# A change to a kernel

A Trainium2 kernel in raw Bass. Each change is traced through the code before it is run; then its result is given, and at the end why.

## The inputs

From the reference program:

~~~python
D_MODEL = 1024
BATCH = 1
SEQ = 512
DEPTH = 1
CHUNK = 64
EPS = 1e-6
RWKV_HEAD = 64
RWKV_HEADS = 8
RWKV_WIDTH = RWKV_HEADS * RWKV_HEAD
DECAY_LORA = 64
ICLR_LORA = 64
GATE_LORA = 128
GN_EPS = 64e-5
MLSTM_HEADS = 4
MLSTM_DK = 64
MLSTM_DV = 128
MLSTM_QK = MLSTM_HEADS * MLSTM_DK
MLSTM_WIDTH = MLSTM_HEADS * MLSTM_DV
CONV_WIDTH = 4
GATE_SOFTCAP = 15.0
MIX_WIDTH = RWKV_WIDTH + MLSTM_WIDTH
RWKV_COLS = 3 * RWKV_WIDTH + DECAY_LORA + ICLR_LORA + GATE_LORA
MLSTM_COLS = 2 * MLSTM_QK + 2 * MLSTM_WIDTH + 2 * MLSTM_HEADS
IN_COLS = RWKV_COLS + MLSTM_COLS
N_GROUPS = 4
EXPERTS_PER_GROUP = 8
N_EXPERTS = N_GROUPS * EXPERTS_PER_GROUP
TOP_K = 2
D_EXPERT = 256
D_CONV = D_MODEL
CONV_WIDTH_2 = 31
SSM_EXPAND = 2
D_INNER = SSM_EXPAND * D_MODEL
HEAD_DIM = 64
N_SSM_HEADS = D_INNER // HEAD_DIM
D_STATE = 128
SSM_CONV_WIDTH = 4
D_XBC = D_INNER + 2 * N_GROUPS * D_STATE
D_FF = ((8 * D_MODEL // 3 + 255) // 256) * 256
NORM_EPS = 1e-6
LN_EPS = 1e-5
def setup_inputs(seed=0):
    out = dict(first_inputs(seed))
    for name, value in second_inputs(seed + 1).items():
        if name != "x":
            out[name + "_2"] = value
    return out
def setup_inputs(seed=0):
    import zlib
    import numpy as np
    out = dict(_drawn_inputs(seed))
    spreads = {}
    factors = {'ada_b': 4.462,
     'mix_norm_w': 7.935,
     'rwkv_w_up': 22.04,
     'rwkv_k_k': 200.0,
     'rwkv_k_a': 4.494,
     'rwkv_gn_w': 64.0,
     'rwkv_gn_b': 200.0,
     'mlstm_conv_b': 200.0,
     'mlstm_i_b': 64.0,
     'mlstm_hn_w': 64.0,
     'ffn_norm_w': 31.816,
     'moe_b_group': 64.0,
     'moe_b_router': 64.0,
     'b_ada_mix_2': 5.571,
     'conv_dw_b_2': 8.0,
     'conv_ln_w_2': 3.976,
     'conv_ln_b_2': 35.732,
     'ssm_conv_b_2': 8.0,
     'd_skip_2': 8.0,
     'ssm_norm_w_2': 3.068,
     'b_ada_ffn_2': 4.781,
     'rwkv_w0': 8.0,
     'mlstm_conv_w': 8.0,
     'mlstm_f_b': 8.0}
    for name, (base, spread) in spreads.items():
        noise = np.random.default_rng([zlib.crc32(name.encode()), seed]).standard_normal(out[name].shape)
        drawn = base * np.exp(spread * noise) if base else spread * noise
        out[name] = __import__('jax').numpy.asarray(drawn.astype(out[name].dtype))
    for name, factor in factors.items():
        out[name] = (out[name] * factor).astype(out[name].dtype)
    return out
~~~

## The kernel

This version passes the check below. Parts that the changes do not touch are left out, as marked.

~~~python
from contextlib import ExitStack
import numpy as np
import concourse.bass as bass
from concourse import mybir
ALU = mybir.AluOpType
ACT = mybir.ActivationFunctionType
F32 = mybir.dt.float32
F32R = mybir.dt.float32r
AX = mybir.AxisListType
P = 128
T = 512
D = 1024
KD = D // P
TT = T // P
RING = 6
MORE = 18
UNIT = 8 * P
PAD = 4
TP = T + PAD
RW = 4
R_TILES = 14
M_TILES = 12
C64 = 64
DECAY = float(np.exp(-0.5))
MH = 4
CAP = 15.0
NE = 32
PAIRS = NE // 2
PAIR_UNITS = 12
MOE_FIRST = 34
MOE_UNITS = PAIRS * PAIR_UNITS
CAP_E = 64
NG = 4
EG = 8
F_TILES = 22
TAPS = 31
# ... lines 37 to 48 left out
COL, NCOL = {}, 0
for _name, _n in COLUMNS:
    COL[_name] = NCOL
# ... lines 52 to 63 left out
SMA, NSMA = {}, 0
# ... lines 65 to 67 left out
MODS = 96
MOD_EARLY = 16
MOD_ARENA = 32
# ... lines 71 to 76 stand in the diff
    "moe_w0": ("v_turned", 4),
    "dt_done": ("moe_w0", 256),
    "moe_w1": ("gate_cols_done", 1),
# ... lines 80 to 111 left out
    "exp_acs": ("r_lora", 2),
    "group_square": ("rate", 4),
    "group_mean": ("r_a", 4),
# ... lines 115 to 120 stand in the diff
    "y_last": ("m_proj", 12),
    "bonus_b": ("r_proj", 14),
    "c_3_landed": ("columns_landed", 16),
    "mod_landed_out": ("consts_landed", 16),
# ... lines 125 to 181 left out
    "h_tok": ("gn_std", 4),
    "logits": ("w_t", 4),
    "group_arg": ("bv", 8),
# ... lines 185 to 190 stand in the diff
    "ffn_hi": ("ssm_hi", 16),
    "ffn_lo": ("ssm_lo", 16),
    "x_kept": ("h_stored0", 32),
# ... lines 194 to 212 left out
class Steps:
    def __init__(self, engine, semaphore):
        self.engine, self.semaphore, self.count = engine, semaphore, 0
    def mark(self, instruction):
        instruction.then_inc(self.semaphore, 1)
        self.count += 1
    def wait(self):
        self.engine.wait_ge(self.semaphore, self.count)
def two_block_program(nc, x_d, w_d, mod_w_d, c_d, col_d, con_d, sma_d, lora_d, combine_d, h_d, y_d, table_d, x_kept_d, out_d):
    with ExitStack() as ctx:
        signals = {}
        def S(name):
            while name in GOES_ON:
                name = GOES_ON[name][0]
            if name not in signals:
                signals[name] = ctx.enter_context(nc.semaphore(name))
            return signals[name]
        def at_count(name, n):
            semaphore = S(name)
            while name in GOES_ON:
                name, before = GOES_ON[name]
                n = n + before
            return semaphore, n
# ... lines 236 to 239 left out
        def halves(name, over, offset, *shape):
            return nc.alloc_sbuf_tensor_at(name, [P, *shape], F32R, offset=base[over] + 4 * offset)
        ring = sb("ring", [P, RING, UNIT])
        xT = sb("xT", [P, KD, T])
        hT = sb("hT", [P, KD, T])
        col = sb("col", [P, NCOL])
        con = sb("con", [P, NCON])
        sma = sb("sma", [P, NSMA])
        mod = sb("mod", [P, 96])
        late = sb("late", [P, 3, D])
        rstd = sb("rstd", [P, 2, T])
        gain = sb("gain", [P, 8])
# ... lines 252 to 256 left out
        AW = 29920
        arena = sb("arena", [P, AW])
        bank = [ctx.enter_context(nc.psum_tensor(f"bank{b}", [P, T], F32)) for b in range(8)]
        def area(offset, *shape):
            n = int(np.prod(shape))
            assert offset + n <= AW, (offset, n)
            v = arena[:, offset:offset + n]
            if len(shape) == 2:
                v = v.rearrange("p (a b) -> p a b", a=shape[0])
            if len(shape) == 3:
                v = v.rearrange("p (a b c) -> p a b c", a=shape[0], b=shape[1])
            return v
        def column(name, i=0, rows=P):
            return col[0:rows, COL[name] + i:COL[name] + i + 1]
        def constant(name, i=0, n=P, rows=P):
            return con[0:rows, CON[name] + i * n:CON[name] + i * n + n]
        def row_to_all(row, rows, lo=0):
# ... lines 274 to 278 left out
        ident, ones, head_ones = constant("ident"), constant("ones"), constant("head_ones")
# ... lines 280 to 282 left out
        silu_c = late[:, 0, :]
        LATE_SLOTS = [(0, late[:, 1, :], 128), (1, late[:, 2, :], 256), ("_a", arena[:, 0:D], 0), ("_b", arena[:, D:2 * D], 0)]
        OUT_SLOTS = [(0, late[:, 1, :], 224), (1, late[:, 2, :], 352), ("_out", arena[:, 8192:8192 + D], 0)]
        lora_up, g_up = late[:, 1, 0:512], late[:, 1, 512:D]
        router_b = sma[:, SMA["router_b"]:SMA["router_b"] + 36]
        hi_ring_1 = [halves("hi_ring_1a", "arena", 23656, UNIT), halves("hi_ring_1b", "arena", 27752, UNIT)]
        hi_ring_2 = halves("hi_ring_2", "arena", AW - 2 * UNIT, 2, UNIT)
# ... lines 290 to 297 stand in the diff
        ring_r = halves("lo_ring", "ring", 0, RING, UNIT)
        hT_r = halves("h_lo", "hT", 0, KD, T)
        mix_h_hi_r = halves("mix_h_hi", "xT", 0, KD, T)
        dt_lo_r = halves("dt_lo", "sma", SMA["dt"], 8, 32)
        dt_hi_r = ctx.enter_context(nc.sbuf_tensor("dt_hi", [P, 8, 32], F32R))
        m_proj = area(0, M_TILES, TP)
        r_proj = area(6192, R_TILES, TP)
# ... lines 305 to 310 left out
        m_square, m_gain = area(15464, MH, T), area(20584, MH, T)
# ... lines 312 to 315 left out
        m_small = area(29336, 64)
        mod_ring = area(19560, MOD_RING, D)
        y_mlstm = area(2064, 4, T)
        def x_in(t, lo=0, n=T):
            return r_proj[:, t, PAD + lo:PAD + lo + n]
        at = {}
# ... lines 322 to 328 left out
        def m_rows(row, lo=0, n=T):
# ... lines 330 to 578 left out
        silu_c2 = area(5152, D)
# ... lines 580 to 693 left out
            def beside(s):
                if s in (0, 2, 4, 6):
                    pairs("rp", s // 2, r_f)
                elif s >= 8:
                    i = (s - 8) // 4
                    turn(i + 1, (kk, b_in, k_f)[i], s % 4)
# ... lines 700 to 948 left out
                    dve.tensor_tensor(into[0].rearrange("p (h t) -> p h t", h=8), bank[at[(kind, q)]][:, :].rearrange("p (h t) -> p h t", h=8), m, ALU.mult).then_inc(S("pairs"), 1)
                else:
                    dve.tensor_tensor(four(into[0]), out[:, 0, :, :], m, ALU.mult)
                    dve.tensor_tensor(four(into[1]), out[:, 1, :, :], m, ALU.mult).then_inc(S("pairs"), 1)
# ... lines 953 to 1048 left out
        first, second = area(7656, TT, EG), area(7696, TT, EG)
        tiny = area(7736, 12 * TT)
        combine = area(7796, TT, NE)
# ... lines 1052 to 1256 left out
            dve.tensor_tensor(combine[:, :, :], picked[:, :, :], rank[:, :, :], ALU.add).then_inc(S("combine"), 1)
# ... lines 1258 to 1401 left out
        def dve_sparse(dve):
# ... lines 1403 to 1405 left out
            def weigh(p, par, stored):
                weight = table_w[:, 2 * p + 1:2 * p + 2] if isinstance(p, int) else table_w[:, bass.ds(p * 2 + 1, 1)]
# ... lines 1408 to 1453 left out
        SH = 8
        y_ssm = area(0, 16, T)
        conv_sig = area(8192, 2, T)
        conv_y = area(9280, KD, T)
# ... lines 1458 to 1488 left out
        DT, DTW, ACS = range(3)
        def ssm_col(which, tt, g):
            c = (which * TT + tt) * NE + SH * g
            return ssm_cols[:, c:c + SH]
        def channel(g, i):
# ... lines 1494 to 1500 stand in the diff
                    i = u // 2
                    if u % 2 == 0:
                        project(("conv_a", g, i), ("conv_y", 2 * (g * TAPS + TAPS - 1) + i + 1), h_tiles, None, None, 6 + i)
                    else:
                        project(("conv_b", g, i), ("conv_gate", 2 * g + i + 1), h_tiles, None, None)
# ... lines 1506 to 1557 left out
            def diag(g, j):
# ... lines 1559 to 1561 left out
                for tt in range(TT):
                    for o in range(2):
                        h = 2 * j + o
                        last = mm(out[64 * o:64 * o + 64, tt * P:tt * P + P], x_dt[:, tt, h * 64:h * 64 + 64], seg[(2 * n + o) % 4][:, tt * P:tt * P + P])
                        if tt == TT - 1:
# ... lines 1567 to 1580 stand in the diff
            for which, row in ((DT, row_dt), (DTW, row_dtw), (ACS, row_acs)):
                for tt in range(TT):
                    c = (which * TT + tt) * NE
                    mm(out[:, c:c + NE], row[0:NE, tt * P:tt * P + P], ident[0:NE, 0:NE])
            mm(out[:, 3 * P:4 * P], ones[0:NE, :], last_rows[0:NE, :]).then_inc(S("ssm_cols_done"), 1)
# ... lines 1586 to 1663 left out
            for n in range(KD):
                project(("g_ssm", n), ("sig", KD + n + 1), h_tiles, None, None)
                project(("ssm_out", n), ("merge_ssm", n + 1), ssm_tiles, "ssm_lo", list(range(1, 17)) if n == 0 else None)
# ... lines 1667 to 1675 stand in the diff
                    ready[0] += 1
            def after(*key):
                upper_through(at[("unit",) + key] + 1)
                act.wait_ge(*at_count("unit_done", at[("unit",) + key]))
            def gate_b(g, i):
# ... lines 1681 to 1685 left out
                act.activation(conv_sig[:, i, :], bank[at[("conv_b", g, i)]][:, :], ACT.Sigmoid).then_inc(S("conv_gate"), 1)
# ... lines 1687 to 1722 left out
            def decays(g, j):
# ... lines 1724 to 1726 left out
                for o in range(2):
# ... lines 1728 to 1731 left out
                    for tt in range(TT):
                        last = act.activation(seg[m % 4][:, tt * P:tt * P + P], bank[at[("acs", m)]][:, tt * P:tt * P + P], ACT.Exp,
                                              bias=ssm_col(ACS, tt, g)[:, m % SH:m % SH + 1], scale=-1.0)
# ... lines 1735 to 1852 left out
        def dve_mix2(dve, steps, modulate, mod_bias):
# ... lines 1854 to 1874 left out
                            dve.scalar_tensor_tensor(conv_y[:, k, back:T], u[:, 0:T - back], w, conv_y[:, k, back:T], ALU.mult, ALU.add).then_inc(S("conv_y"), 1)
# ... lines 1876 to 1969 left out
            dve.tensor_tensor(row_dtw[0:NE, :], row_tmp[0:NE, :], row_dt[0:NE, :], ALU.mult).then_inc(S("rows"), 1)
# ... lines 1971 to 2062 left out
            dve.wait_ge(*at_count("mod", 5))
            for n in range(KD):
                dve.wait_ge(*at_count("unit_done", at[("unit", "w_out2", n)]))
                dve.scalar_tensor_tensor(xT[:, n, :], bank[at[("w_out2", n)]][:, :], mod[:, G_2 + n:G_2 + n + 1], xT[:, n, :],
                                         ALU.mult, ALU.add).then_inc(S("x_mix2"), 1)
        ffn_act = area(0, F_TILES, T)
        ffn_silu = area(11264, 2, T)
# ... lines 2070 to 2084 stand in the diff
                act.activation(ffn_hi_r[:, n, :], ffn_act[:, n, :], ACT.Copy).then_inc(S("ffn_hi"), 1)
            for n in range(F_TILES):
                act.wait_ge(*at_count("unit_done", at[("unit", "ffn_gate", n)]))
                if n >= 2:
                    act.wait_ge(*at_count("ffn_act", n - 1))
                act.activation(ffn_silu[:, n % 2, :], bank[at[("ffn_gate", n)]][:, :], ACT.Silu).then_inc(S("ffn_silu"), 1)
# ... lines 2091 to 2093 left out
        def dve_ffn2(dve, steps):
            def lower(n):
                dve.wait_ge(*at_count("ffn_hi", n + 1))
                dve.tensor_tensor(ffn_act_r[:, n, :], ffn_act[:, n, :], ffn_hi_r[:, n, :].bitcast(F32), ALU.subtract).then_inc(S("ffn_lo"), 1)
# ... lines 2098 to 2100 left out
                dve.tensor_tensor(ffn_act[:, n, :], ffn_silu[:, n % 2, :], bank[at[("ffn_up", n)]][:, :], ALU.mult).then_inc(S("ffn_act"), 1)
# ... lines 2102 to 2104 left out
            for n in range(KD):
                dve.wait_ge(*at_count("unit_done", at[("unit", "ffn_down", n)]))
                dve.scalar_tensor_tensor(xT[:, n, :], bank[at[("ffn_down", n)]][:, :], mod[:, G_3 + n:G_3 + n + 1], xT[:, n, :],
                                         ALU.mult, ALU.add).then_inc(S("x_ffn2"), 1)
        def act_square(act, name, k):
            act.activation(hT[:, k, :], xT[:, k, :], ACT.Square).then_inc(S(name + "_square"), 1)
        def act_std(act, name):
            act.wait_ge(*at_count(name + "_sum", 1))
            act.activation(rstd[:, 0, :], bank[at[(name, "sum")]][:, :], ACT.Sqrt, bias=column("eps_norm"), scale=1 / D).then_inc(S(name + "_std"), 1)
        def act_shift(act, name, shift):
# ... lines 2115 to 2121 stand in the diff
            dve.wait_ge(*at_count(name + "_std", 1))
            steps.mark(dve.reciprocal(rstd[:, 1, :], rstd[:, 0, :]))
            steps.wait()
            for k in range(KD):
                g = gain[:, k:k + 1] if scale is not None else column(weight, k)
# ... lines 2127 to 2146 stand in the diff
            def lower(u, done):
# ... lines 2148 to 2164 stand in the diff
                hi, w = hi_unit(u), ring[:, u % RING, :]
                pool.tensor_tensor(hi, w, column("zero").broadcast_to([P, UNIT]), ALU.add).then_inc(S("split_hi"), 1)
                pool.wait_ge(*at_count("split_hi", done))
                pool.tensor_tensor(ring_r[:, u % RING, :], w, hi.bitcast(F32), ALU.subtract).then_inc(S("split"), 1)
# ... lines 2169 to 2178 stand in the diff
            pool.wait_ge(*at_count("gates_hi", 1))
            pool.tensor_tensor(gates_lo_r[:, :, :], gates_w, gates_hi_r[:, :, :].bitcast(F32), ALU.subtract).then_inc(S("gates_lo"), 1)
# ... lines 2181 to 2187 stand in the diff
            def mm(out, lhsT, rhs, start=True, stop=True):
                return pe.matmul(out, lhsT, rhs, start=start, stop=stop, skip_group_check=True)
            def flip(out, x):
                return pe.matmul(out, x, ident, start=True, stop=True, is_transpose=True, skip_group_check=True)
            rotation = [8]
            def take(key, freed_by, b=None):
                if b is None:
                    b = turn[0] % rotation[0]
                    turn[0] = (b + 1) % rotation[0]
                if freed[b] is not None:
                    pe.wait_ge(*at_count(*freed[b]))
                freed[b] = freed_by
                at[key] = b
                return bank[b]
            def project_split(key, freed_by, rhs, ready, counts, b=None):
                out = None
                n = len(rhs)
                for u in range(-(-n // 8)):
                    w_hi, w_lo = (w.rearrange("p (k n) -> p k n", k=8) for w in (
                        hi_unit(unit[0]), ring_r[:, unit[0] % RING, :]))
                    unit[0] += 1
                    pe.wait_ge(*at_count("split", unit[0] - unsplit[0]))
                    if out is None:
                        out = take(key, freed_by, b)
                    for k in range(min(8, n - 8 * u)):
                        i = 8 * u + k
                        if counts:
                            pe.wait_ge(*(at_count(ready, counts[i]) if isinstance(counts[i], int) else at_count(*counts[i])))
                        hi, lo = rhs[i]
                        mm(out[:, :], w_hi[:, k, :], hi, i == 0, False)
                        mm(out[:, :], w_lo[:, k, :], hi, False, False)
# ... lines 2219 to 2237 stand in the diff
                for k in range(KD):
                    w_hi, w_lo = (w[:, k, 4 * i:4 * i + 4] for w in (gates_hi_r, gates_lo_r))
                    hi, lo = h_tiles[k]
                    mm(out[0:MH, :], w_hi, hi, k == 0, False)
# ... lines 2242 to 2260 left out
            pe_head_sums(pe, mm, take)
            r_tiles(11, 12, 13)
            pe_rwkv(pe, mm, flip, take)
# ... lines 2264 to 2282 stand in the diff
                if i < MOD_ARENA:
                    slot, into = i % MOD_RING, mod_ring[:, i % MOD_RING, :]
                    if i >= MOD_RING:
                        sp.wait_ge(*at_count("mod_used", i - MOD_RING + 1))
                elif i < MOD_LATE:
                    slot, into = 1, late[:, 2, :]
                    sp.wait_ge(*at_count("mod_used", i))
                elif i < MOD_OUT:
                    slot, into, _ = LATE_SLOTS[(i - MOD_LATE) % 4]
                    sp.wait_ge(*at_count("mod_used", max(MOD_LATE, i - 3)))
                else:
# ... lines 2294 to 2329 stand in the diff
            for i in range(MOD_ARENA + 5, MOD_LATE):
                load_mod(i)
            sp.wait_ge(*at_count("u", 2 * TT))
# ... lines 2333 to 2335 left out
            sp.dma_start(silu_c2, c_d[1:2, :].broadcast_to([P, D])).then_inc(S("c_2_landed"), 16)
            sp.dma_start(x_flat, x_d).then_inc(S("x_landed"), 16)
# ... lines 2338 to 2393 left out
            with sp.Fori(out_units // RING + 9, rounds) as i:
                for u in range(RING):
                    sp.wait_ge(*at_count("unit_done", (i - 1) * RING + u + 1))
                    sp.dma_start(ring[:, u, :], w_d[i * RING + u]).then_inc(S(f"landed{u}"), 16)
            for u in range(total % RING):
                sp.wait_ge(*at_count("unit_done", (rounds - 1) * RING + u + 1))
                sp.dma_start(ring[:, u, :], w_d[rounds * RING + u]).then_inc(S(f"landed{u}"), 16)
            for k in range(KD):
                sp.wait_ge(*at_count("norm_out2_h", k + 1))
                sp.dma_start(out_d[:, k * T:k * T + T], hT[:, k, :]).then_inc(S("stored"), 16)
            sp.wait_ge(*at_count("stored", 16 * KD))
        @block.scalar
        def _(act):
# ... lines 2407 to 2424 stand in the diff
            act.wait_ge(*at_count("pads", 2))
            def r_tile(t):
                if M_TILES + t + 2 < in_units:
                    act_upper(act, M_TILES + t + 2)
                act.wait_ge(*at_count("unit_done", at[("unit", "r", t)]))
                act.activation(x_in(t), bank[at[("r", t)]][:, :], ACT.Copy).then_inc(S("r_proj"), 1)
# ... lines 2431 to 2452 left out
            act_std(act, "norm_ffn")
            act_shift(act, "norm_ffn", SH_F)
            act_moe(act, steps)
            for k in range(KD):
# ... lines 2457 to 2462 stand in the diff
                act_square(act, "norm_mix2", k)
            act_std(act, "norm_mix2")
            act.wait_ge(*at_count("x_kept", 16 * KD))
            act_shift_split(act, "norm_mix2", SH_2, mix_h_hi_r)
# ... lines 2467 to 2473 left out
            for k in range(KD):
                act.wait_ge(*at_count("x_ffn2", k + 1))
                act_square(act, "norm_out2", k)
            act_std(act, "norm_out2")
# ... lines 2478 to 2486 stand in the diff
                        slot, landed, w = i % MOD_RING, 16 * (i // MOD_RING + 1), mod_ring[:, i % MOD_RING, :]
                    elif i < MOD_LATE:
                        slot, landed, w = 1, 16 * (MOD_ARENA // MOD_RING + i - MOD_ARENA + 1), late[:, 2, :]
                    elif i < MOD_OUT:
                        slot, w, before = LATE_SLOTS[(i - MOD_LATE) % 4]
                        landed = before + 16 * ((i - MOD_LATE) // 4 + 1)
                    else:
                        slot, w, before = OUT_SLOTS[(i - MOD_OUT) % 3]
                        landed = before + 16 * ((i - MOD_OUT) // 3 + 1)
# ... lines 2496 to 2513 stand in the diff
            dve_q_head(dve)
            dve_gate_cols(dve)
            dve_shift(dve, 3)
            modulate(MOD_ARENA, MOD_ARENA + 1)
# ... lines 2518 to 2539 left out
            dve.wait_ge(*at_count("x_landed", 32))
            for n in range(KD):
                dve.wait_ge(*at_count("unit_done", at[("unit", "w_out", n)]))
# ... lines 2543 to 2545 left out
            mod_bias(MOD_LATE, MOD_OUT)
            dve.wait_ge(*at_count("mod", 4))
            dve_norm(dve, steps, "norm_ffn", "ffn_norm_w", SC_F)
            dve_moe(dve, steps)
# ... lines 2550 to 2570 stand in the diff
            pool_moe(pool)
            pool.wait_ge(*at_count("smalls_landed", 32))
            pool.tensor_tensor(dt_hi_r[:, :, :], dt_w, column("zero").rearrange("p (a b) -> p a b", a=1).broadcast_to([P, KD, 32]), ALU.add).then_inc(S("dt_hi"), 1)
# ... lines 2574 to 2580 stand in the diff
    kt = k // P
    units = -(-kt // 8)
# ... lines 2583 to 2669 left out
    rows = lambda w: w.reshape(KD, P, -1).transpose(1, 0, 2).reshape(P, -1)
# ... lines 2671 to 2678 left out
def kernel(**inputs):
# ... lines 2680 to 2695 left out
    combine = nc.dram_tensor("combine_dram", (NE, T), F32, kind="Internal").ap()
# ... lines 2697 to 2704 left out
~~~

## The check

Each version is built for the chip and then run in the instruction-level simulator with its race detector on. The run must end, and the outputs must be finite and agree with the reference within bounds. A version can fail by a data race, a semaphore race, a deadlock, NaN or inf, wrong values, a read of memory that it has not written, or a refusal by the build. The simulator fills memory that was never written with NaN and refuses most reads of bytes that still belong to an earlier tile.

## Change 1, to the kernel above

~~~diff
--- before.py
+++ after.py
@@ -71,6 +71,7 @@
 MOD_LATE = 40
 MOD_OUT = 64
 MOD_RING = 4
+FIRST = 6
 SH_M, SC_M, G_M, SH_F, SC_F, G_F = (8 * i for i in range(6))
 SH_2, SC_2, G_2, SH_3, SC_3, G_3 = (48 + 8 * i for i in range(6))
 GOES_ON = {
@@ -115,6 +116,7 @@
     "group_gain": ("m_state", 3),
     "ln_log": ("smalls_landed", 32),
     "later": ("x_landed", 32),
+    "c_2_landed": ("x_landed_b", 16),
     "mod_landed_a": ("pads", 2),
     "mod_landed_b": ("gates_done", 2),
     "gn_scaled": ("gate_bias", 2),
@@ -185,6 +187,8 @@
     "second_arg": ("u", 8),
     "assigned": ("sa", 16),
     "totals": ("r_state_sum", 7),
+    "combine": ("split_first", 6),
+    "table_clear": ("ones", 1),
     "moe_up": ("y_raw", 8),
     "sparse_act": ("gn_centred", 4),
     "norm_ffn2_hi": ("norm_mix2_hi", 8),
@@ -290,8 +294,25 @@
         SPLIT_1 = M_TILES + R_TILES + KD
         IN_UNITS = 14 * NG
         MIX_UNITS = IN_UNITS + 2 * KD
+        MIX_FIRST = MOE_FIRST + MOE_UNITS
+        FFN_FIRST = MIX_FIRST + MIX_UNITS + 4 * KD
+        hi_start_2 = halves("hi_start_2", "arena", 22616, 2, UNIT)
+        hi_late = halves("hi_late", "late", D, UNIT)
+        hi_ffn = [hi_late[:, :], hi_ring_2[:, FFN_FIRST % 2, :], hi_ring_2[:, 1 - FFN_FIRST % 2, :]]
         def hi_unit(u):
-            return hi_ring_1[u % 2][:, :] if u < SPLIT_1 else hi_ring_2[:, u % 2, :]
+            if u < SPLIT_1:
+                return hi_ring_1[u % 2][:, :]
+            if u < MIX_FIRST + 2:
+                return hi_start_2[:, u - MIX_FIRST, :]
+            if u < FFN_FIRST:
+                return hi_ring_2[:, u % 2, :]
+            return hi_ffn[(u - FFN_FIRST) % 3]
+        first_w = area(6192, FIRST, UNIT)
+        first_lo_r = halves("first_lo", "arena", 6192, FIRST, UNIT)
+        first_hi_r = halves("first_hi", "arena", 13416, FIRST, UNIT)
+        early_ones = area(6192 + FIRST * UNIT, P)
+        def mod_column(i):
+            return i if i >= MOD_EARLY else (SC_M if i % 2 == 0 else SH_M) + i // 2
         in_h_hi_r = halves("in_h_hi", "xT", 0, KD, T)
         gates_lo_r = halves("gates_lo", "sma", SMA["gates"], 8, 8)
         gates_hi_r = ctx.enter_context(nc.sbuf_tensor("gates_hi", [P, 8, 8], F32R))
@@ -1494,7 +1515,7 @@
             return 4 * g + i if i < 4 else (16 if i == 4 else 20) + g
         def n_ssm_conv(g, r, tap):
             return 24 * g + 8 * (r // 2) + 2 * tap + r % 2 + 1
-        def pe_mix2(pe, mm, flip, take, project, rotation):
+        def pe_mix2(pe, mm, flip, take, project, project_both, norm_add, rotation):
             h_tiles = [(mix_h_hi_r[:, k, :], hT_r[:, k, :]) for k in range(KD)]
             def unit_in(g, u):
                 if u < 4:
@@ -1567,14 +1588,16 @@
                             last.then_inc(S("y_diag_done"), 1)
             pe.wait_ge(*at_count("dt_lo", 1))
             out = take(("dt",), ("dt_raw", 1))
-            for k in range(KD):
-                pe.wait_ge(*at_count("norm_mix2_h", k + 1))
+            def dt_rows(k):
                 hi, lo = h_tiles[k]
                 mm(out[0:NE, :], dt_hi_r[:, k, :], hi, k == 0, False)
                 mm(out[0:NE, :], dt_lo_r[:, k, :], hi, False, False)
                 last = mm(out[0:NE, :], dt_hi_r[:, k, :], lo, False, k == KD - 1)
-            last.then_inc(S("dt_done"), 1)
-            for u in range(8):
+                if k == KD - 1:
+                    last.then_inc(S("dt_done"), 1)
+            project_both([(("conv_a", 0, 0), ("conv_y", 2 * (TAPS - 1) + 1), 6), (("conv_b", 0, 0), ("conv_gate", 1), None)],
+                         h_tiles, "norm_mix2_h", dt_rows)
+            for u in range(2, 8):
                 unit_in(0, u)
             out = take(("ssm_cols",), ("ssm_cols", 2))
             pe.wait_ge(*at_count("rows", 2))
@@ -1667,9 +1690,14 @@
             merged_tiles = [(merged_hi_r[:, k, :], merged_r[k][:, :]) for k in range(KD)]
             for n in range(KD):
                 project(("w_out2", n), ("x_mix2", n + 1), merged_tiles, "merged_lo", list(range(1, KD + 1)) if n == 0 else None)
+                if n == 0:
+                    out = take(("norm_ffn2", "sum"), ("norm_ffn2_std", 1))
+                else:
+                    norm_add("norm_ffn2", out, n - 1)
+            norm_add("norm_ffn2", out, KD - 1)
         def act_mix2(act, steps):
             first = at["first_split"]
-            ready = [first]
+            ready = [first + 4]
             def upper_through(u):
                 while ready[0] <= min(u, first + MIX_UNITS - 1):
                     act_upper(act, ready[0])
@@ -2070,15 +2098,20 @@
         ffn_act_r = halves("ffn_act_lo", "arena", 0, F_TILES, T)
         ffn_hi_r = halves("ffn_act_hi", "arena", 12288, F_TILES, T)
         ffn_h_hi_r = halves("ffn_h_hi", "arena", 23552, KD, T)
-        def pe_ffn2(pe, mm, take, project):
+        def pe_ffn2(pe, mm, take, project, project_both, norm_add):
             h_tiles = [(ffn_h_hi_r[:, k, :], hT_r[:, k, :]) for k in range(KD)]
-            for n in range(F_TILES):
-                first = list(range(1, KD + 1)) if n == 0 else None
-                project(("ffn_gate", n), ("ffn_silu", n + 1), h_tiles, "norm_ffn2_h", first)
+            project_both([(("ffn_gate", 0), ("ffn_silu", 1), None), (("ffn_up", 0), ("ffn_act", 1), None)], h_tiles, "norm_ffn2_h")
+            for n in range(1, F_TILES):
+                project(("ffn_gate", n), ("ffn_silu", n + 1), h_tiles, None, None)
                 project(("ffn_up", n), ("ffn_act", n + 1), h_tiles, None, None)
             act_tiles = [(ffn_hi_r[:, k, :], ffn_act_r[:, k, :]) for k in range(F_TILES)]
             for n in range(KD):
                 project(("ffn_down", n), ("x_ffn2", n + 1), act_tiles, "ffn_lo", list(range(1, F_TILES + 1)) if n == 0 else None)
+                if n == 0:
+                    out = take(("norm_out2", "sum"), ("norm_out2_std", 1))
+                else:
+                    norm_add("norm_out2", out, n - 1)
+            norm_add("norm_out2", out, KD - 1)
         def act_ffn2(act, steps):
             def upper(n):
                 act.wait_ge(*at_count("ffn_act", n + 1))
@@ -2115,7 +2148,7 @@
             for k in range(KD):
                 act.wait_ge(*at_count(name + "_scaled", k + 1))
                 act.activation(hT[:, k, :], hT[:, k, :], ACT.Identity, bias=mod[:, shift + k:shift + k + 1]).then_inc(S(name + "_h"), 1)
-        def dve_norm(dve, steps, name, weight, scale, in_place=False):
+        def dve_norm(dve, steps, name, weight, scale, in_place=False, between=None):
             if scale is not None:
                 steps.mark(dve.scalar_tensor_tensor(gain[:, :], mod[:, scale:scale + KD], 1.0,
                                                     col[:, COL[weight]:COL[weight] + KD], ALU.add, ALU.mult))
@@ -2127,20 +2160,27 @@
                 dst = xT if in_place else hT
                 dve.scalar_tensor_tensor(dst[:, k, :], xT[:, k, :], g, rstd[:, 1, :], ALU.mult, ALU.mult).then_inc(
                     S(name + ("_scaled" if scale is not None else "_h")), 1)
+                if between is not None and k:
+                    between(k - 1)
+            if between is not None:
+                between(KD - 1)
         def act_shift_split(act, name, shift, upper_r):
             for k in range(KD):
                 act.wait_ge(*at_count(name + "_scaled", k + 1))
                 act.activation(upper_r[:, k, :], hT[:, k, :], ACT.Identity, bias=mod[:, shift + k:shift + k + 1]).then_inc(S(name + "_hi"), 1)
-        def dve_lower(dve, name, shift, upper_r):
-            for k in range(KD):
-                dve.wait_ge(*at_count(name + "_hi", k + 1))
-                dve.scalar_tensor_tensor(hT_r[:, k, :], hT[:, k, :], mod[:, shift + k:shift + k + 1], upper_r[:, k, :].bitcast(F32),
-                                         ALU.add, ALU.subtract).then_inc(S(name + "_h"), 1)
+        def dve_lower(dve, name, shift, upper_r, k):
+            dve.wait_ge(*at_count(name + "_hi", k + 1))
+            dve.scalar_tensor_tensor(hT_r[:, k, :], hT[:, k, :], mod[:, shift + k:shift + k + 1], upper_r[:, k, :].bitcast(F32),
+                                     ALU.add, ALU.subtract).then_inc(S(name + "_h"), 1)
         def n_landed(u):
             return 16 * ((u if u < MOE_FIRST else u - MOE_UNITS) // RING + 1)
         def act_upper(act, u):
+            if u < FIRST:
+                act.wait_ge(*at_count(f"landed{u}", 16))
+                act.activation(first_hi_r[:, u, :], first_w[:, u, :], ACT.Copy).then_inc(S("split_hi"), 1)
+                return
             act.wait_ge(*at_count(f"landed{u % RING}", n_landed(u)))
-            if u >= 2:
+            if u >= MIX_FIRST + 4 or FIRST + 2 <= u < MIX_FIRST:
                 act.wait_ge(*at_count("unit_done", u - 1))
             act.activation(hi_unit(u), ring[:, u % RING, :], ACT.Copy).then_inc(S("split_hi"), 1)
         def pool_lower(pool, first, count, before):
@@ -2148,17 +2188,24 @@
                 pool.wait_ge(*at_count("split_hi", done))
                 pool.tensor_tensor(ring_r[:, u % RING, :], ring[:, u % RING, :], hi_unit(u).bitcast(F32), ALU.subtract).then_inc(S("split"), 1)
             start = 0
-            if first == 0:
-                for u in range(RING):
-                    lower(u, u + 1)
+            if first == FIRST:
+                for j in range(RING):
+                    lower(first + j, before + j + 1)
+                    if j == 2:
+                        pool.wait_ge(*at_count("unit_done", FIRST))
+                        pool.memset(r_proj[:, :, 0:PAD], 0.0).then_inc(S("pads"), 1)
                 split_gates(pool)
+                start = 1
+            if first == MIX_FIRST:
+                for j in range(RING):
+                    lower(first + j, before + j + 1)
                 start = 1
             with pool.Fori(start, count // RING) as i:
                 for j in range(RING):
                     lower(first + j, i * RING + (before + j + 1))
             for j in range(count // RING * RING, count):
                 lower(first + j, before + j + 1)
-        def pool_split(pool, first, count, before):
+        def pool_split(pool, first, count, before, homes=2):
             def split(u, landed, used, done):
                 pool.wait_ge(*at_count(f"landed{u % RING}", landed))
                 pool.wait_ge(*at_count("unit_done", used))
@@ -2169,10 +2216,10 @@
             with pool.Fori(0, count // RING) as i:
                 for j in range(RING):
                     u = first + j
-                    split(u, i * 16 + n_landed(u), i * RING + (u - 1), i * RING + (before + j + 1))
+                    split(u, i * 16 + n_landed(u), i * RING + (u + 1 - homes), i * RING + (before + j + 1))
             for j in range(count // RING * RING, count):
                 u = first + j
-                split(u, n_landed(u), u - 1, before + j + 1)
+                split(u, n_landed(u), u + 1 - homes, before + j + 1)
         def split_gates(pool):
             pool.wait_ge(*at_count("smalls_landed", 32))
             pool.tensor_tensor(gates_hi_r[:, :, :], gates_w, column("zero").rearrange("p (a b) -> p a b", a=1).broadcast_to([P, KD, 8]), ALU.add).then_inc(S("gates_hi"), 1)
@@ -2181,7 +2228,7 @@
         block = ctx.enter_context(nc.Block())
         @block.tensor
         def _(pe):
-            unsplit = [0]
+            unsplit = [FIRST]
             unit = [0]
             turn = [0]
             freed = [None] * 8
@@ -2219,19 +2266,61 @@
                         last = mm(out[:, :], w_hi[:, k, :], lo, False, i == n - 1)
                     last.then_inc(S("unit_done"), 1)
                 at[("unit",) + key] = unit[0]
-            def norm_sum(name, freed_by):
+            def project_both(keys, rhs, ready, beside=None):
+                outs, pairs = [], []
+                for key, freed_by, b in keys:
+                    pairs.append([w.rearrange("p (k n) -> p k n", k=8) for w in (hi_unit(unit[0]), ring_r[:, unit[0] % RING, :])])
+                    unit[0] += 1
+                    at[("unit",) + key] = unit[0]
+                pe.wait_ge(*at_count("split", unit[0] - unsplit[0]))
+                for key, freed_by, b in keys:
+                    outs.append(take(key, freed_by, b))
+                for k in range(KD):
+                    pe.wait_ge(*at_count(ready, k + 1))
+                    if beside is not None:
+                        beside(k)
+                    hi, lo = rhs[k]
+                    for out, (w_hi, w_lo) in zip(outs, pairs):
+                        mm(out[:, :], w_hi[:, k, :], hi, k == 0, False)
+                        mm(out[:, :], w_lo[:, k, :], hi, False, False)
+                        last = mm(out[:, :], w_hi[:, k, :], lo, False, k == KD - 1)
+                        if k == KD - 1:
+                            last.then_inc(S("unit_done"), 1)
+            def norm_add(name, out, k, by=ones):
+                pe.wait_ge(*at_count(name + "_square", k + 1))
+                last = mm(out[:, :], by, hT[:, k, :], k == 0, k == KD - 1)
+                if k == KD - 1:
+                    last.then_inc(S(name + "_sum"), 1)
+            def norm_sum(name, freed_by, by=ones):
                 out = take((name, "sum"), freed_by)
                 for k in range(KD):
-                    pe.wait_ge(*at_count(name + "_square", k + 1))
-                    last = mm(out[:, :], ones, hT[:, k, :], k == 0, k == KD - 1)
-                last.then_inc(S(name + "_sum"), 1)
+                    norm_add(name, out, k, by)
+            def first_units():
+                outs = [take(("m", u), ("m_proj", u + 1)) for u in range(FIRST)]
+                for k in range(KD):
+                    hi, lo = h_tiles[k]
+                    w = slice(k * P, k * P + P)
+                    pe.wait_ge(*at_count("norm_mix_hi", k + 1))
+                    for u in range(FIRST):
+                        if k == 0:
+                            pe.wait_ge(*at_count("split_first", u + 1))
+                        mm(outs[u][:, :], first_hi_r[:, u, w], hi, k == 0, False)
+                        mm(outs[u][:, :], first_lo_r[:, u, w], hi, False, False)
+                    pe.wait_ge(*at_count("norm_mix_h", k + 1))
+                    for u in range(FIRST):
+                        last = mm(outs[u][:, :], first_hi_r[:, u, w], lo, False, k == KD - 1)
+                        if k == KD - 1:
+                            last.then_inc(S("unit_done"), 1)
+                for u in range(FIRST):
+                    unit[0] += 1
+                    at[("unit", "m", u)] = unit[0]
+            pe.wait_ge(*at_count("ones", 1))
+            norm_sum("norm_mix", ("norm_mix_std", 1), early_ones)
+            h_tiles = [(in_h_hi_r[:, k, :], hT_r[:, k, :]) for k in range(KD)]
+            first_units()
+            for t in range(FIRST, M_TILES):
+                project_split(("m", t), ("m_proj", t + 1), h_tiles, None, None)
             pe.wait_ge(*at_count("consts_landed", 16))
-            norm_sum("norm_mix", ("norm_mix_std", 1))
-            h_tiles = [(in_h_hi_r[:, k, :], hT_r[:, k, :]) for k in range(KD)]
-            def h_counts(first):
-                return list(range(1, KD + 1)) if first else None
-            for t in range(M_TILES):
-                project_split(("m", t), ("m_proj", t + 1), h_tiles, "norm_mix_h", h_counts(t == 0))
             pe.wait_ge(*at_count("gates_lo", 1))
             for i in range(2):
                 out = take(("gate", i), ("gate_raw", i + 1))
@@ -2264,19 +2353,20 @@
             y_tiles = [(y_hi_r[:, RW + n, :], y_mlstm_r[:, n, :]) for n in range(MH)] + [(y_hi_r[:, n, :], y_rwkv_r[:, n, :]) for n in range(RW)]
             for n in range(KD):
                 project_split(("w_out", n), ("x_mix", n + 1), y_tiles, "y_lo", [1, 2, 3, 4, ("y_last", 2), 7, 7, 7] if n == 0 else None)
-            norm_sum("norm_ffn", ("norm_ffn_std", 1))
+                if n == 0:
+                    out = take(("norm_ffn", "sum"), ("norm_ffn_std", 1))
+                else:
+                    norm_add("norm_ffn", out, n - 1)
+            norm_add("norm_ffn", out, KD - 1)
             pe_moe(pe, mm, flip, take, unit, freed)
             norm_sum("norm_out", ("norm_out_std", 1))
             norm_sum("norm_mix2", ("norm_mix2_std", 1))
             at["first_split"] = unit[0]
-            unsplit[0] = unit[0] - SPLIT_1
+            unsplit[0] = unit[0] - (SPLIT_1 - FIRST)
             rotation[0] = 6
-            pe_mix2(pe, mm, flip, take, project_split, rotation)
+            pe_mix2(pe, mm, flip, take, project_split, project_both, norm_add, rotation)
+            pe_ffn2(pe, mm, take, project_split, project_both, norm_add)
             at["splits"] = unit[0] - at["first_split"]
-            norm_sum("norm_ffn2", ("norm_ffn2_std", 1))
-            pe_ffn2(pe, mm, take, project_split)
-            at["splits"] = unit[0] - at["first_split"]
-            norm_sum("norm_out2", ("norm_out2_std", 1))
         @block.sync
         def _(sp):
             def load_mod(i):
@@ -2294,36 +2384,38 @@
                     slot, into, _ = OUT_SLOTS[(i - MOD_OUT) % 3]
                     if i >= MOD_OUT + 3:
                         sp.wait_ge(*at_count("mod_used", i - 2))
-                sp.dma_start(into, mod_w_d[i]).then_inc(S(f"mod_landed{slot}"), 16)
+                sp.dma_start(into, mod_w_d[mod_column(i)]).then_inc(S(f"mod_landed{slot}"), 16)
             def load_unit(u):
-                if u >= RING:
+                if u >= 2 * RING:
                     sp.wait_ge(*at_count("unit_done", u - RING + 1))
-                sp.dma_start(ring[:, u % RING, :], w_d[u]).then_inc(S(f"landed{u % RING}"), 16)
+                into = first_w[:, u, :] if u < FIRST else ring[:, u % RING, :]
+                sp.dma_start(into, w_d[u]).then_inc(S(f"landed{u % RING}"), 16)
             x_flat = xT[:, :, :].rearrange("p a b -> p (a b)")
             sp.dma_start(silu_c, c_d[0:1, :].broadcast_to([P, D])).then_inc(S("c_landed"), 16)
-            for i in range(MOD_RING):
+            for i, name in enumerate(("x_landed", "x_landed_b")):
+                sp.dma_start(x_flat[:, i * 4 * T:(i + 1) * 4 * T], x_d[:, i * 4 * T:(i + 1) * 4 * T]).then_inc(S(name), 16)
+            units = w_d.shape[0]
+            for u in range(FIRST):
+                load_unit(u)
+                if u == 2:
+                    sp.dma_start(col[:, :], col_d).then_inc(S("columns_landed"), 16)
+            for i in range(MOD_EARLY):
                 load_mod(i)
-            sp.dma_start(col[:, :], col_d).then_inc(S("columns_landed"), 16)
-            sp.dma_start(x_flat, x_d).then_inc(S("x_landed"), 16)
-            for i in range(MOD_RING, MOD_EARLY):
-                load_mod(i)
+            for u in range(FIRST, 2 * RING):
+                load_unit(u)
             sp.dma_start(con[:, :], con_d).then_inc(S("consts_landed"), 16)
-            units = w_d.shape[0]
-            for u in range(RING):
-                load_unit(u)
-                if u == 0:
-                    sp.dma_start(sma[:, :], sma_d).then_inc(S("smalls_landed"), 16)
-                    sp.dma_start(late[:, 1, :], lora_d).then_inc(S("smalls_landed"), 16)
+            sp.dma_start(sma[:, :], sma_d).then_inc(S("smalls_landed"), 16)
+            sp.dma_start(late[:, 1, :], lora_d).then_inc(S("smalls_landed"), 16)
             for i in range(MOD_EARLY, MOD_EARLY + MOD_RING):
                 load_mod(i)
-            for u in range(RING, 2 * RING):
+            in_units = M_TILES + R_TILES
+            for i in range(MOD_EARLY + MOD_RING, MOD_ARENA):
+                if i % 2 == 0:
+                    load_unit(2 * RING + (i - MOD_EARLY - MOD_RING) // 2)
+                load_mod(i)
+            for u in range(3 * RING, in_units):
                 load_unit(u)
-                for i in range(2):
-                    load_mod(MOD_EARLY + MOD_RING + 2 * (u - RING) + i)
-            in_units = M_TILES + R_TILES
-            for u in range(2 * RING, in_units):
-                load_unit(u)
-                if u == 2 * RING:
+                if u == 3 * RING:
                     load_mod(MOD_ARENA)
                 if u >= 22:
                     load_mod(MOD_ARENA + u - 21)
@@ -2407,18 +2499,23 @@
             steps = Steps(act, S("scalar_step"))
             act.wait_ge(*at_count("c_landed", 16))
             act.activation(silu_c, silu_c, ACT.Silu).then_inc(S("silu_c"), 1)
+            for k in range(KD):
+                act.wait_ge(*at_count("x_landed" if k < 4 else "x_landed_b", 16))
+                act_square(act, "norm_mix", k)
+            for u in range(4):
+                act_upper(act, u)
             act.wait_ge(*at_count("columns_landed", 16))
-            act.wait_ge(*at_count("x_landed", 16))
-            for k in range(KD):
-                act_square(act, "norm_mix", k)
             act_std(act, "norm_mix")
+            for u in range(4, FIRST):
+                act_upper(act, u)
             act_shift_split(act, "norm_mix", SH_M, in_h_hi_r)
             in_units = M_TILES + R_TILES
-            for u in range(2):
+            for u in range(FIRST, FIRST + 2):
                 act_upper(act, u)
             act.wait_ge(*at_count("pads", 1))
             for t in range(M_TILES):
-                act_upper(act, t + 2)
+                if t >= FIRST:
+                    act_upper(act, t + 2)
                 act.wait_ge(*at_count("unit_done", at[("unit", "m", t)]))
                 act.activation(m_proj[:, t, PAD:TP], bank[at[("m", t)]][:, :], ACT.Sigmoid if t >= 8 else ACT.Copy).then_inc(S("m_proj"), 1)
             act_mlstm_gates(act, steps)
@@ -2457,6 +2554,8 @@
                 act.wait_ge(*at_count("x_moe", k + 1))
                 act_square(act, "norm_out", k)
             act_std(act, "norm_out")
+            for u in range(MIX_FIRST, MIX_FIRST + 4):
+                act_upper(act, u)
             for k in range(KD):
                 act.wait_ge(*at_count("norm_out_h", k + 1))
                 act.dma_start(x_kept_d[:, k * T:k * T + T], xT[:, k, :]).then_inc(S("x_kept"), 16)
@@ -2478,9 +2577,6 @@
         @block.vector
         def _(dve):
             steps = Steps(dve, S("vector_step"))
-            dve.wait_ge(*at_count("columns_landed", 16))
-            for i, name in enumerate(("mlstm_i_b", "mlstm_f_b")):
-                dve.tensor_scalar(m_small[0:MH, i:i + 1], column(name, rows=MH), 1 / CAP, None, ALU.mult).then_inc(S("gate_bias"), 1)
             def modulate(lo, hi):
                 for i in range(lo, hi):
                     if i < MOD_ARENA:
@@ -2496,18 +2592,40 @@
                     dve.wait_ge(*at_count(f"mod_landed{slot}", landed))
                     if i in (0, 48, MOD_OUT):
                         dve.wait_ge(*at_count("silu_c", 1 + (0, 48, MOD_OUT).index(i)))
-                    dve.scalar_tensor_tensor(w, w, 1.0, silu_c2 if 48 <= i < MOD_OUT else silu_c, ALU.mult, ALU.mult, accum_out=mod[:, i:i + 1]).then_inc(S("mod_used"), 1)
+                    dve.scalar_tensor_tensor(w, w, 1.0, silu_c2 if 48 <= i < MOD_OUT else silu_c, ALU.mult, ALU.mult, accum_out=mod[:, mod_column(i):mod_column(i) + 1]).then_inc(S("mod_used"), 1)
             def mod_bias(lo, hi):
                 dve.wait_ge(*at_count("mod_used", hi))
                 dve.tensor_tensor(mod[:, lo:hi], mod[:, lo:hi], col[:, COL["ada_b"] + lo:COL["ada_b"] + hi], ALU.add).then_inc(S("mod"), 1)
-            modulate(0, MOD_EARLY)
-            mod_bias(0, MOD_EARLY)
-            dve.wait_ge(*at_count("mod", 1))
-            dve_norm(dve, steps, "norm_mix", "mix_norm_w", SC_M)
-            dve_lower(dve, "norm_mix", SH_M, in_h_hi_r)
+            def early_gain(k):
+                dve.wait_ge(*at_count("mod_used", 2 * k + 2))
+                both = slice(SH_M + k, SC_M + k + 1, SC_M - SH_M)
+                bias = slice(COL["ada_b"] + SH_M + k, COL["ada_b"] + SC_M + k + 1, SC_M - SH_M)
+                steps.mark(dve.tensor_tensor(mod[:, both], mod[:, both], col[:, bias], ALU.add))
+                steps.wait()
+                steps.mark(dve.scalar_tensor_tensor(gain[:, k:k + 1], mod[:, SC_M + k:SC_M + k + 1], 1.0, column("mix_norm_w", k), ALU.add, ALU.mult))
+            for u in range(FIRST):
+                dve.wait_ge(*at_count("split_hi", u + 1))
+                dve.tensor_tensor(first_lo_r[:, u, :], first_w[:, u, :], first_hi_r[:, u, :].bitcast(F32), ALU.subtract).then_inc(S("split_first"), 1)
+            dve.wait_ge(*at_count("norm_mix_std", 1))
+            steps.mark(dve.reciprocal(rstd[:, 1, :], rstd[:, 0, :]))
+            dve.wait_ge(*at_count("columns_landed", 16))
+            modulate(0, 2)
+            early_gain(0)
+            for k in range(KD):
+                steps.wait()
+                dve.scalar_tensor_tensor(hT[:, k, :], xT[:, k, :], gain[:, k:k + 1], rstd[:, 1, :], ALU.mult, ALU.mult).then_inc(S("norm_mix_scaled"), 1)
+                if k < KD - 1:
+                    modulate(2 * k + 2, 2 * k + 4)
+                dve_lower(dve, "norm_mix", SH_M, in_h_hi_r, k)
+                if k < KD - 1:
+                    early_gain(k + 1)
+            dve.engine_nop().then_inc(S("mod"), 1)
+            for i, name in enumerate(("mlstm_i_b", "mlstm_f_b")):
+                dve.tensor_scalar(m_small[0:MH, i:i + 1], column(name, rows=MH), 1 / CAP, None, ALU.mult).then_inc(S("gate_bias"), 1)
             modulate(MOD_EARLY, MOD_ARENA)
             mod_bias(MOD_EARLY, MOD_ARENA)
             dve_q_k(dve)
+            dve.wait_ge(*at_count("consts_landed", 16))
             dve_gate_rows(dve, steps)
             for t in range(3):
                 dve_shift(dve, t)
@@ -2550,21 +2668,18 @@
             dve.wait_ge(*at_count("x_moe", KD))
             dve_norm(dve, steps, "norm_out", "final_norm_w", None, in_place=True)
             dve.wait_ge(*at_count("norm_out_h", KD))
-            dve_norm(dve, steps, "norm_mix2", "norm_mix_w_2", SC_2)
-            dve_lower(dve, "norm_mix2", SH_2, mix_h_hi_r)
+            dve_norm(dve, steps, "norm_mix2", "norm_mix_w_2", SC_2, between=lambda k: dve_lower(dve, "norm_mix2", SH_2, mix_h_hi_r, k))
             dve_mix2(dve, steps, modulate, mod_bias)
             dve.wait_ge(*at_count("x_mix2", KD))
-            dve_norm(dve, steps, "norm_ffn2", "norm_ffn_w_2", SC_3)
-            dve_lower(dve, "norm_ffn2", SH_3, ffn_h_hi_r)
+            dve_norm(dve, steps, "norm_ffn2", "norm_ffn_w_2", SC_3, between=lambda k: dve_lower(dve, "norm_ffn2", SH_3, ffn_h_hi_r, k))
             dve_ffn2(dve, steps)
             dve.wait_ge(*at_count("x_ffn2", KD))
             dve_norm(dve, steps, "norm_out2", "final_norm_w_2", None)
         @block.gpsimd
         def _(pool):
             pool.memset(m_proj[:, :, 0:PAD], 0.0).then_inc(S("pads"), 1)
-            pool.memset(r_proj[:, :, 0:PAD], 0.0).then_inc(S("pads"), 1)
-            pool.wait_ge(*at_count("columns_landed", 16))
-            pool_lower(pool, 0, M_TILES + R_TILES, 0)
+            pool.memset(early_ones, 1.0).then_inc(S("ones"), 1)
+            pool_lower(pool, FIRST, M_TILES + R_TILES - FIRST, FIRST)
             pool_rwkv(pool, Steps(pool, S("pool_step")))
             pool.wait_ge(*at_count("y_in_done", 2 * TT))
             pool_split(pool, M_TILES + R_TILES, KD, M_TILES + R_TILES)
@@ -2574,7 +2689,9 @@
             pool.wait_ge(*at_count("dt_hi", 1))
             pool.tensor_tensor(dt_lo_r[:, :, :], dt_w, dt_hi_r[:, :, :].bitcast(F32), ALU.subtract).then_inc(S("dt_lo"), 1)
             pool_lower(pool, at["first_split"], MIX_UNITS, SPLIT_1)
-            pool_split(pool, at["first_split"] + MIX_UNITS, at["splits"] - MIX_UNITS, SPLIT_1 + MIX_UNITS)
+            pool_split(pool, MIX_FIRST + MIX_UNITS, 4 * KD, SPLIT_1 + MIX_UNITS)
+            pool.wait_ge(*at_count("mod_used", MODS))
+            pool_split(pool, FFN_FIRST, at["splits"] - (FFN_FIRST - MIX_FIRST), SPLIT_1 + FFN_FIRST - MIX_FIRST, 3)
 def _units(w, columns=None):
     w = w if columns is None else w[:, columns]
     k, n = w.shape
~~~

### Trace

1. Hunks in order:
 - Constants: `FIRST = 6`. `GOES_ON` gains `c_2_landed`, `combine` and `table_clear`.
 - Homes: `hi_start_2` (arena 22616), `hi_late`, `hi_ffn`, a new `hi_unit`, `first_w`, `first_lo_r`, `first_hi_r`, `early_ones`, `mod_column`.
 - `pe_mix2` and `pe_ffn2`: `project_both`, and norm sums mixed with projections.
 - `act_mix2`: `ready` starts 4 later.
 - `dve_norm` gets `between`; `dve_lower` works on one k.
 - `act_upper`: first branch and new wait condition.
 - `pool_lower`: unrolled first round, pads moved. `pool_split`: `homes`.
 - PE: `first_units`. SP: new load order, x in two halves.
 - Activation, vector and gpsimd bodies follow the new order.

2. Spaces. `first_w` covers 6192 to 12336 and `early_ones` 12336 to 12464, both inside `r_proj` (6192 to 13416). `first_hi_r` covers 13416 to 19560, where `mod_ring` begins. The `r_proj` pads are cleared only after `unit_done` reaches 6, and r tiles wait for `pads` 2. `early_ones` is read in the first norm sum, earlier on PE than `first_units`. No clash in the printed uses. Other users of 13416 to 19560 stand in lines left out.

3. Could units 0 and 6 mix increments on `landed0`? The Trainium skill's DMA page warns about two DMAs in flight on one semaphore. SP issues units 0 to 5, then `load_mod(4)` waits for `mod_used` 1. DVE reaches its first `modulate` only after `split_hi` 6, and each of those follows `landed{u}` 16. So all six first loads are complete before unit 6 is issued; `n_landed(6)` is 32, which agrees.

4. x semaphores. `x_landed` gets 16 for the first half and 16 at the later reload, giving the 32 that DVE awaits. `x_landed_b` gets 16, and `c_2_landed` continues from 16. `combine` continues from 6 increments of `split_first`, and `table_clear` from 1 of `ones`. The bases agree.

5. Early modulation. i=0 writes column 8 and i=1 column 0; i=14 writes 15 and i=15 writes 7. SP loads `mod_w_d[mod_column(i)]` into the same slot i%4. `early_gain(0)` waits `mod_used` 2, `early_gain(7)` waits 16. The slices pick k and k+8. `steps.wait()` stands between the add and the gain, and again before the scaled write, so Activation's shift read after `norm_mix_scaled` is ordered too.

6. `first_units`: six banks of eight, the norm sum in bank 0 and units in banks 1 to 6. Every group starts at k=0 in its own bank and ends at k=7. `split_first` 1 to 6 guard the halves. `unsplit` 6 makes unit 6 wait for `split` 1, matching the first lower of `pool_lower(pool, FIRST, 20, FIRST)`, which waits for `split_hi` 7. In its Fori, j=0 uses `hi_unit(6)`, slot 0 of `hi_ring_1`, also the home of unit 12 and unit 18. That loop is consistent.

7. Norm sums held open. After `w_out` 0 takes a bank, the sum takes the next, and n=1 to 7 take seven banks. With rotation 8 none returns to the sum's bank. In `pe_mix2` rotation starts at 6; with 6, n=6 would wait on `norm_ffn2_std`. The list is passed in as something `pe_mix2` can change, but its assignment is in lines left out, so this stays open and carries no verdict.

8. Mix split homes. `MIX_FIRST` = 34 + 16·12 = 226. Split counts: 28 before, so `unsplit` is 226−28 = 198 and units 226 and 227 wait for `split` 30. Activation writes 226 and 227 to `hi_start_2`, 228 and 229 to `hi_ring_2` slots 0 and 1. Unit 230 waits for `unit_done` 229, which covers unit 228. Its writes are coherent with `hi_unit`.

9. Does the Pool follow the same homes? `pool_lower(pool, at["first_split"], MIX_UNITS, SPLIT_1)` has first=226, count=56+16=72. The unrolled round handles 226 to 231 correctly. Then `with pool.Fori(start, count // RING)` runs i=1 to 11, with body `lower(first + j, i * RING + (before + j + 1))`. The home is chosen in Python from `u = first + j`, not from i. For j=0 this is `hi_unit(226)`, and 226 < 228, so the operand is `hi_start_2[:, 0, :]`; j=1 gives `hi_start_2[:, 1, :]`.

10. Trip i=1, j=0 handles unit 232. Activation put its upper half at `hi_unit(232)` = `hi_ring_2[:, 0, :]`. The Pool subtracts `hi_start_2[:, 0, :]`, holding unit 226's upper half or whatever later took 22616 to 23640. PE reads `hi_unit(232)`, slot 0 of `hi_ring_2`, with `ring_r` slot 4. If unit 226's half is still there, upper plus lower is about 2·w232 − w226 instead of w232. The middle trip i=6 does this to units 262 and 263, and i=11 to 292 and 293. Twenty-two units get a wrong lower half. j=2 to 5 keep parity and are right. No semaphore repairs this: `split_hi` only certifies that Activation wrote the other place.

11. Could the stale read also be a race? Any writer of 22616 to 24664 during the second mix is in lines left out, so an unordered write is possible but not shown.

12. Remaining: `FFN_FIRST` = 330. `hi_ffn` cycles by 3 and the Fori step is 6, so homes repeat correctly. Unit 330 uses `hi_late` after `mod_used` 96. Unit 331 uses slot 0, last held by 328, and waits for `unit_done` 329; unit 332 uses slot 1 after 330. These close. The 32 units from 298 keep parity.

13. Ranking. The wrong home in the Pool's Fori is met on every schedule and corrupts large terms of 22 weight units in the conv, SSM and output projections, far beyond rounding. A race report over the reused arena area could come earlier, and the rotation question is unseen. The forecast is finite but wrong values.

Verdict before the run: it gives wrong values (chance of passing: 4 in 100).

### Result

The version failed with a data race.

~~~text
RaceCondition: Single-core race (core 0)
WRITE(arena) without proper synchronization with prior op READ(hi_start_2_52) which is Pool instruction #165, but this WRITE is only synchronized with Pool instructions through #164.
Prior Instruction I-15536 :  PL TensorTensor wait:S[split_hi]>=R[Pool_tmp_15533] out=[dt.float32r@lo_ring_58_set+4096:[[6144, 128], [1, 1024]]] in=[dt.float32@ring_set+4096:[[6144, 128], [1, 1024]], dt.float32@hi_start_2_52_set:[[2048, 128], [1, 1024]]] op=AluOpType.subtract  update:S[split]++1
Current Instruction I-11440 : ACT Activation wait:S[gate_cols_done]>=258 out=[dt.float32@arena_set+22616:[[29920, 128], [1, 512]]] in=[dt.float32@bank5_set:[[512, 128], [1, 512]], 0, 1, 0] func=ActivationFunctionType.Copy  update:S[m_square]++1
~~~

## Trying a fix

Steps 9 and 10 found this fault. Pool instruction #165 reads `hi_start_2_52` under a register wait, beside `lo_ring` slot 4: the `Fori` body at j=0. Activation's `m_square` write to arena 22616 is ordered only through #164. The loop needs its steady homes, those of `first + RING + j`.

~~~diff
--- before.py
+++ after.py
@@ -2203,5 +2203,5 @@
             with pool.Fori(start, count // RING) as i:
                 for j in range(RING):
-                    lower(first + j, i * RING + (before + j + 1))
+                    lower(first + RING + j, i * RING + (before + j + 1))
             for j in range(count // RING * RING, count):
                 lower(first + j, before + j + 1)
~~~

Both calls unroll their first round, so the loop starts at trip 1. Units 232 and 233 then name the `hi_ring_2` slots that Activation fills; RING is even, so later trips agree, and `ring` slots and counts stay. For `FIRST`, units 12 to 17 remain in `hi_ring_1`. The last Pool reads of `hi_start_2` are then those that `split` 29 and 30 certify. The rotation in `pe_mix2` and unseen users of the arena could still hide a second fault. Chance of passing: 80 in 100.

The patched version passed the check.

The run confirms that the loop's fixed home caused the race, and no second fault showed under the check; the patched version was not run on a chip. The patch cures the fault: it changes which bytes the loop subtracts and adds no wait. It gives up no part of the change. No other printed place needs mending: the `Fori` in `pool_split` is only called from units whose homes repeat every six.

## Why change 1 failed

The rule is that an operand chosen in Python inside a hardware loop is the same in every trip, so the home must repeat with the loop's step. Before the change, `hi_unit` depended only on parity from `SPLIT_1` on, and RING is even, so one choice served every trip.

A chip would be harmed even if the two accesses never met: by the code, the Pool subtracts another unit's upper half or reused bytes.

The trace in hindsight. Steps 9 and 10 found the real cause, and their count of 22 units is right. Step 13 still forecast wrong values.

The miss is step 11, which set the race aside because the later writer was not visible. It did not ask what ordering a stray read could have. `hi_start_2 = halves("hi_start_2", "arena", 22616, 2, UNIT)` is a home for two units only, in an arena whose areas are reused. The waits that order the `m_square` write stand in lines left out, but the patched version adds no wait and passed, so under the check they cover the reads of units 226 and 227. The unpatched loop keeps reading the area through unit 293. The check runs with a race detector, which stopped at such a pair before outputs were compared.

Step 7 left the sum's bank open under `rotation[0] = 6`. The patched version has the same lines, and no fault was reported there.

To carry over. When a buffer choice made in Python inside a hardware loop stops being periodic in the loop's step, check each trip's home, starting from the loop's first unit. If a stray read falls in a reused area, weigh a race report ahead of wrong values.
